# A change to a kernel

A Trainium2 kernel in Tile. Each change is traced through the code before it is run; then its result is given, and at the end why.

## The inputs

From the reference program:

~~~python
D_MODEL = 1024
BATCH = 1
SEQ = 128
DEPTH = 1
DEC_BATCH = 1
DEC_SEQ = 2048
PAST_LEN = 128
GRID_W = 64
N_HEADS = 4
HEAD_DIM = 64
V_DIM = 2 * HEAD_DIM
QK_WIDTH = N_HEADS * 2 * HEAD_DIM
ATTN_WIDTH = N_HEADS * V_DIM
CONV_WIDTH = D_MODEL - ATTN_WIDTH
CONV_K = 3
IN_WIDTH = 2 * QK_WIDTH + ATTN_WIDTH + 3 * CONV_WIDTH
D_FF = -(-8 * D_MODEL // (3 * 256)) * 256
ROPE_THETA = 10000.0
Q_BLOCK = 128
EPS = 1e-6
ATTN_SCALE = HEAD_DIM ** -0.5
kernel_name = "hybrid_diffattn_shortconv_dit_step"
_drawn_inputs = setup_inputs
def setup_inputs(seed: int = 0) -> dict:
    key = jax.random.key(seed)
    ks = jax.random.split(key, 24)
    f32 = jnp.float32
    nrm = lambda k, s, sc: jax.random.normal(k, s, f32) * sc
    gain = lambda k, s: 1.0 + 0.1 * jax.random.normal(k, s, f32)
    return {
        "x_prompt": nrm(ks[0], (BATCH, SEQ, D_MODEL), 1.0),
        "x_sample": nrm(ks[1], (DEC_BATCH, DEC_SEQ, D_MODEL), 1.0),
        "cache_k": nrm(ks[2], (DEC_BATCH, DEPTH, PAST_LEN, N_HEADS, 2 * HEAD_DIM), 1.0),
        "cache_v": nrm(ks[3], (DEC_BATCH, DEPTH, PAST_LEN, N_HEADS, V_DIM), 1.0),
        "c": nrm(ks[4], (DEC_BATCH, D_MODEL), 1.0),
        "c_ctx": nrm(ks[5], (D_MODEL,), 1.0),
        "w_ada": nrm(ks[6], (DEPTH, D_MODEL, 6 * D_MODEL), 0.5 * D_MODEL ** -0.5),
        "b_ada": nrm(ks[7], (DEPTH, 6 * D_MODEL), 0.02),
        "g_attn_pre": gain(ks[8], (DEPTH, D_MODEL)),
        "g_attn_post": gain(ks[9], (DEPTH, D_MODEL)),
        "g_ffn_pre": gain(ks[10], (DEPTH, D_MODEL)),
        "g_ffn_post": gain(ks[11], (DEPTH, D_MODEL)),
        "w_in": nrm(ks[12], (DEPTH, D_MODEL, IN_WIDTH), D_MODEL ** -0.5),
        "conv_w": nrm(ks[13], (DEPTH, CONV_K, CONV_WIDTH), CONV_K ** -0.5),
        "conv_b": nrm(ks[14], (DEPTH, CONV_WIDTH), 0.02),
        "lambda_q1": nrm(ks[15], (DEPTH, HEAD_DIM), 0.1),
        "lambda_k1": nrm(ks[16], (DEPTH, HEAD_DIM), 0.1),
        "lambda_q2": nrm(ks[17], (DEPTH, HEAD_DIM), 0.1),
        "lambda_k2": nrm(ks[18], (DEPTH, HEAD_DIM), 0.1),
        "g_subln": gain(ks[19], (DEPTH, V_DIM)),
        "w_out": nrm(ks[20], (DEPTH, D_MODEL, D_MODEL), D_MODEL ** -0.5),
        "w_ffn_in": nrm(ks[21], (DEPTH, D_MODEL, 2 * D_FF), D_MODEL ** -0.5),
        "w_ffn_out": nrm(ks[22], (DEPTH, D_FF, D_MODEL), D_FF ** -0.5),
    }
def setup_inputs(seed=0):
    import zlib
    import numpy as np
    out = dict(_drawn_inputs(seed))
    spreads = {}
    factors = {'cache_k': 8.0,
     'cache_v': 8.0,
     'conv_b': 27.271,
     'lambda_q1': 7.626,
     'lambda_k1': 8.0,
     'lambda_q2': 8.0,
     'lambda_k2': 200.0,
     'g_subln': 3.471}
    for name, (base, spread) in spreads.items():
        noise = np.random.default_rng([zlib.crc32(name.encode()), seed]).standard_normal(out[name].shape)
        drawn = base * np.exp(spread * noise) if base else spread * noise
        out[name] = __import__('jax').numpy.asarray(drawn.astype(out[name].dtype))
    for name, factor in factors.items():
        out[name] = (out[name] * factor).astype(out[name].dtype)
    return out
~~~

## The kernel

This version passes the check below. Parts that the changes do not touch are left out, as marked.

~~~python
from contextlib import ExitStack
import concourse.bass as bass
import concourse.tile as tile
from concourse import mybir
from concourse.masks import make_identity
from concourse._compat import with_exitstack
F32 = mybir.dt.float32
F32R = mybir.dt.float32r
AF = mybir.ActivationFunctionType
ALU = mybir.AluOpType
AX = mybir.AxisListType
PSUM = bass.MemoryType.PSUM
DRAM = bass.MemoryType.DRAM
P = 128
D = 1024
KT = 8
NLAT = 2048
NT = 16
NALL = 2176
NH = 4
FF = 2816
NF = 22
EPS = 1e-6
SCALE = 0.125
ONE_MINUS_LI = 0.8
LI = 0.2
KC = ((0, 436), (436, 436), (872, 436), (1308, 436), (1744, 432))
SUB = 384
POOLW = 960
RATE = (670, 1500)
CHUNK = ((0, 1, 2, 8, 3), (4, 5, 6, 7))
@with_exitstack
def layer(ctx, tc, x_prompt, x_sample, cache_k, cache_v, cond, w_ada, b_ada, gcol, grow,
# ... lines 34 to 36 left out
    V, S, G, T = nc.vector, nc.scalar, nc.gpsimd, nc.tensor
    const = ctx.enter_context(tc.tile_pool(name="const", bufs=1))
    dram = ctx.enter_context(tc.tile_pool(name="dram", bufs=1, space=DRAM))
    ident = const.tile([P, P], F32, name="ident")
    make_identity(nc, ident)
    identr = const.tile([P, P], F32R, name="identr")
    V.tensor_copy(identr, ident)
    mhalf = const.tile([P, 2], F32, name="mhalf")
    V.memset(mhalf, -0.5)
    mone = const.tile([P, 2], F32, name="mone")
    V.memset(mone, -1.0)
    ud = [dram.tile([2, P, KT, 256], F32, name=f"ud{i}") for i in range(9)]
    kd = [dram.tile([NH, 2, P, w], F32, name=f"kd{w}") for w in (1792, 384)]
    kpd = dram.tile([NH, 2, P, P], F32, name="kpd")
    qd = [dram.tile([NH, 2, 64, 2, 256], F32, name=f"qd{i}") for i in range(9)]
    vd = dram.tile([18, P, NH, 256], F32, name="vd")
    mixh = [dram.tile([NH, 2, P, 256], F32, name=f"mixh{i}") for i in range(9)]
    mixc = dram.tile([4, 2, P, NALL], F32, name="mixc")
    x2d = [dram.tile([P, D], F32, name=f"x2d{i}") for i in range(17)]
    u2d = [dram.tile([2, P, KT, P], F32, name=f"u2d{i}") for i in range(8)]
    ggd = dram.tile([2, 2, P, D], F32, name="ggd")
    def dma(out, in_):
        out, in_ = (x.bitcast(F32) if x.dtype == F32R else x for x in (out, in_))
        nc.sync.dma_start(out, in_)
    def split(h, l, src, eng=None):
        S.copy(h, src)
        (eng or V).tensor_tensor(l, src, h.bitcast(F32), op=ALU.subtract)
    def rsqrt_mean(pool, ss, n, width, name, eng=None):
        r = pool.tile([P, width], F32, tag=name, name=name, bufs=2)
        (eng or V).tensor_scalar(r, ss, 1.0 / n, EPS, op0=ALU.mult, op1=ALU.add)
        G.tensor_tensor(r, r, mhalf[:, :width], op=ALU.pow)
        return r
    gc = const.tile([P, 2, KT], F32, name="gc")
    dma(gc, gcol)
    modc = const.tile([P, 4, 2, KT], F32, name="modc")
    cw = const.tile([P, 4, 4], F32, name="cw")
    g08 = const.tile([P, P], F32, name="g08")
    sel = const.tile([5, 2], F32, name="sel")
    selb = const.tile([5, 2, P], F32, name="selb")
    neglam = const.tile([P, 1], F32, name="neglam")
    r2s = const.tile([P, 17], F32, name="r2s")
    cm = const.tile([P, KT, 4], F32R, name="cm")
    def pool(name, **kw):
        st = ExitStack()
        return st, st.enter_context(tc.tile_pool(name=name, reuse_waits="tile", **{"bufs": 1, **kw}))
    x_wq, wp = pool("wqv", side="left")
    x_p1, p1 = pool("p1", side="left")
    x_wk, wk = pool("wk", side="right")
    x_ad, ad = pool("ad0", side="right")
    x_psu, psu = pool("psu", space=PSUM, bufs=2)
    x_psk, psk = pool("psk", space=PSUM, bufs=2)
    x_psq, psq = pool("psq", space=PSUM, bufs=3)
    x_psm, psm = pool("psm", space=PSUM)
    iv = ident[0:5, 0:5]
    V.tensor_tensor(sel, iv[:, 0:2], iv[:, 2:4], op=ALU.add)
    V.tensor_scalar(sel, sel, iv[:, 4:5], None, op0=ALU.add)
    V.tensor_copy(selb, sel.unsqueeze(2).to_broadcast([5, 2, P]))
    cs = ad.tile([P, KT, 2], F32, name="cs")
    dma(cs, cond)
    S.activation(cs, cs, AF.Silu)
    split(cm[:, :, 0:2], cm[:, :, 2:4], cs)
    def ada(blk, ring):
        ps = psm.tile([P, 512], F32, tag="psm", name="adaps")
        nk = 4 if ring == 3 else 2
        for kk in range(8 // nk):
            raw = ad.tile([P, nk * 256], F32, tag="raw", name="raw", bufs=3)
            dma(raw, w_ada[blk, :, kk * nk * 256:(kk + 1) * nk * 256])
            ah = ad.tile([P, nk * 256], F32R, tag="ah", name="ah", bufs=2)
            al = ad.tile([P, nk * 256], F32R, tag="al", name="al", bufs=2)
            with tc.high_priority(offset=400):
                split(ah, al, raw)
                for j in range(nk):
                    kt = nk * kk + j
                    T.matmul(ps[0:4, 0:256], cm[:, kt, :], ah[:, j * 256:(j + 1) * 256],
                             start=(kt == 0), stop=False)
                    T.matmul(ps[0:4, 0:256], cm[:, kt, :], al[:, j * 256:(j + 1) * 256],
                             start=False, stop=(kt == 7))
        m = ad.tile([5, 256], F32, tag="mrow", name="mrow", bufs=2)
        dma(m[4:5, :], b_ada[blk:blk + 1, :])
        S.copy(m[0:4, :], ps[0:4, 0:256])
        return m, ps
    def ada_cols(blk, i, kt, ring=2):
        m, ps = ada(blk, ring)
        with tc.high_priority(offset=400):
            for j in range(2):
                T.matmul(ps[:, 256 + 2 * j:258 + 2 * j], m[:, j * P:(j + 1) * P], sel, start=True, stop=True)
            V.tensor_copy(modc[:, i + 1, :, kt], ps[:, 256:258])
            V.tensor_scalar(modc[:, i, :, kt], ps[:, 258:260], 1.0, None, op0=ALU.add)
            V.tensor_scalar(modc[:, i, :, kt], modc[:, i, :, kt], gc[:, i // 2, kt:kt + 1], None, op0=ALU.mult)
    def ada_gate(blk, which, quarter):
        m, ps = ada(blk, 2)
        cols = slice(quarter * 256, quarter * 256 + 256)
        gr = ad.tile([P, 256], F32, tag="gr", name="gr")
        dma(gr, grow[which:which + 1, cols].rearrange("a b -> (a b)").partition_broadcast(P))
        with tc.high_priority(offset=400):
            for c in range(2):
                T.matmul(ps[:, c * 256:c * 256 + 256], selb[:, c, :], m, start=True, stop=True)
            go = ad.tile([P, 2, 256], F32, tag="go", name="go")
            V.tensor_tensor(go, ps.rearrange("p (c w) -> p c w", c=2), gr.unsqueeze(1).to_broadcast([P, 2, 256]),
                            op=ALU.mult)
            dma(ggd[which, :, :, cols].rearrange("c p w -> p c w"), go)
    wh, wl = {}, {}
    def qkv_weights(kt, js):
        raw = ad.tile([P, 2, 512], F32, tag="rawq", name="rawq", bufs=3)
        dma(raw[:, :len(js)], w_qkv[kt][:, js[0]:js[-1] + 1])
        for n, j in enumerate(js):
            pw = wk if j == 1 else wp
            h = pw.tile([P, 512], F32R, name=f"wh{j}_{kt}")
            l = pw.tile([P, 512], F32R, name=f"wl{j}_{kt}")
            split(h, l, raw[:, n, :], G)
            wh[j, kt], wl[j, kt] = h, l
    def norm_rows(src):
        xt = p1.tile([P, D], F32, tag="xt", name="xt", bufs=4)
        dma(xt, src)
        junk = p1.tile([P, D], F32, tag="junk", name="junk")
        ss = p1.tile([P, 1], F32, tag="ss", name="ss", bufs=2)
        S.activation(junk, xt, AF.Square, accum_out=ss)
        r = rsqrt_mean(p1, ss, D, 1, "rr")
        G.tensor_scalar(xt, xt, r, 1.0, op0=ALU.mult, op1=ALU.mult)
        return xt
    def group_rows(gi):
        if gi == 8:
            return [norm_rows(x_prompt)]
        return [norm_rows(x_sample[(2 * gi + i) * P:(2 * gi + i + 1) * P, :]) for i in range(2)]
    def u_part(xs, gi, kk, between=None):
        n, c = len(xs), int(gi == 8)
        w = n * P
        up = psu.tile([P, 512], F32, tag="psu", name="up")
        ut = p1.tile([P, 2, 256], F32, tag="ut", name="ut", bufs=2)
        h = p1.tile([P, 2, 256], F32R, tag="uh", name="uh", bufs=6)
        l = p1.tile([P, 2, 256], F32R, tag="ul", name="ul", bufs=6)
        for a in range(2):
            kt = 2 * kk + a
            for i in range(n):
                T.transpose(up[:, a * 256 + i * P:a * 256 + (i + 1) * P],
                            xs[i][:, kt * P:(kt + 1) * P], ident)
            V.tensor_scalar(ut[:, a, :w], up[:, a * 256:a * 256 + w],
                            modc[:, 0, c, kt:kt + 1], modc[:, 1, c, kt:kt + 1],
                            op0=ALU.mult, op1=ALU.add)
            if between:
                split(h[:, a, :w], l[:, a, :w], ut[:, a, :w])
                between(kt, h[:, a, :], l[:, a, :])
        if not between:
            split(h[:, :, :w], l[:, :, :w], ut[:, :, :w])
        dma(ud[gi][0, :, 2 * kk:2 * kk + 2, :w], h[:, :, :w])
        dma(ud[gi][1, :, 2 * kk:2 * kk + 2, :w], l[:, :, :w])
        return [(h[:, a, :], l[:, a, :]) for a in range(2)]
    def qkv_mm(pq, u, i, j, kt):
        sl = slice(i * P, (i + 1) * P)
        T.matmul(pq, u[kt][0][:, sl], wh[j, kt], start=(kt == 0), stop=False)
        T.matmul(pq, u[kt][0][:, sl], wl[j, kt], start=False, stop=False)
        T.matmul(pq, u[kt][1][:, sl], wh[j, kt], start=False, stop=(kt == 7))
    def stack(st_list, dst, flip):
        n = len(st_list)
        for a in range(4):
            tp = psk.tile([P, 512], F32, tag="psk", name="tp")
            tv = tp.rearrange("p (m t) -> p m t", m=2)
            for m in range(2):
                for i, st in enumerate(st_list):
                    T.transpose(tp.bitcast(F32R)[:, m * 256 + i * P:m * 256 + (i + 1) * P],
                                st[:, 2 * a + m, :], identr)
            o = p1b.tile([P, 2, 256], F32R, tag="sto", name="sto", bufs=2)
            if a % 2 == flip:
                S.copy(o[:, :, :n * P], tv[:, :, :n * P])
            else:
                V.tensor_copy(o[:, :, :n * P], tv[:, :, :n * P])
            dst(a, o, n * P)
    def heads_split(src):
        st = p1b.tile([P, 8, P], F32R, tag="st", name="st", bufs=3)
        sv = src.rearrange("p (m d) -> p m d", m=8)
        split(st[:, :, 0:64], st[:, :, 64:128], sv)
        return st
    def v_split(src, kt):
        vt = p1b.tile([P, NH, 256], F32R, tag="vt", name="vt")
        sv = src.rearrange("p (h d) -> p h d", h=NH)
        split(vt[:, :, 0:128], vt[:, :, 128:256], sv)
        dma(vd[kt], vt)
    def k_store(cols):
        def f(a, o, n):
            part, c0 = (kd[0], cols) if cols < 1792 else (kd[1], cols - 1792)
            dma(part[a, :, :, c0:c0 + n].rearrange("m p t -> p m t"), o[:, :, :n])
        return f
    def q_store(i):
        def f(a, o, n):
            for s in range(2):
                dma(qd[i][a, s, :, :, :n], o[s * 64:(s + 1) * 64, :, :n])
        return f
    def kp_store(a, o, n):
        dma(kpd[a].rearrange("m p t -> p m t"), o[:, :, :n])
    def rotated(pq, rt, i):
        t1 = p1b.tile([P, 512], F32, tag="t1", name="t1", bufs=2)
        t2 = p1b.tile([P, 512], F32, tag="t2", name="t2")
# ... lines 229 to 237 left out
        G.tensor_tensor(t1, t1, t2, op=ALU.add)
        return t1
    def qkv_out(pq, gi, i, j, rt, sts):
        if gi == 8 and j > 0:
            so = p1b.tile([P, 512], F32, tag="t1", name="so", bufs=2)
            V.tensor_copy(so, pq)
            dma(state_k if j == 1 else state_v, so)
        if j == 2:
            v_split(pq, 2 * gi + i if gi < 8 else 17)
        else:
            sts.append(heads_split(pq if gi == 8 else rotated(pq, rt, i)))
    def out_stack(gi, j, sts):
        if j == 0:
            stack(sts, q_store(gi), 0)
        elif j == 1:
            stack(sts, k_store(gi * 256) if gi < 8 else kp_store, 1)
    u = {0: {}}
    pq0 = {(i, 1): psk.tile([P, 512], F32, tag="psk", name="pq0") for i in range(2)}
    for i in range(2):
        pq0[i, 0] = psq.tile([P, 512], F32, tag="psq", name="pq0")
    ada_cols(0, 0, 0, 3)
    xs = group_rows(0)
    qkv_weights(0, (0, 1))
    def follow(kt, h, l):
        u[0][kt] = (h, l)
        if kt < 7:
            ada_cols(kt + 1, 0, kt + 1, 3)
            qkv_weights(kt + 1, (0, 1))
        for (i, j), pq in pq0.items():
            qkv_mm(pq, u[0], i, j, kt)
    for kk in range(4):
        u_part(xs, 0, kk, follow)
    for kt in range(KT):
        qkv_weights(kt, (2,))
    x_ad.close()
    x_ad, ad = pool("ad1", side="right")
    x_pb, p1b = pool("p1b", side="left")
    lt = ad.tile([P, 4, 64], F32, name="lt")
    dma(lt, lams.partition_broadcast(P))
    V.tensor_tensor(lt[:, 0:2, :], lt[:, 0:4:2, :], lt[:, 1:4:2, :], op=ALU.mult)
    ls = ad.tile([P, 2], F32, name="ls")
# ... lines 279 to 284 left out
    V.tensor_scalar(g08, g08, ONE_MINUS_LI, None, op0=ALU.mult)
    V.tensor_scalar(ls[:, 0:1], neglam, 0.0, None, op0=ALU.mult)
    V.tensor_scalar(g08, g08, ls[:, 0:1], None, op0=ALU.add)
    def qkv_group(gi, mid):
        n = 1 if gi == 8 else 2
        rt = None
        if gi < 8:
            rt = p1.tile([P, 2, 2, 64], F32, tag="rt", name="rt", bufs=2)
            dma(rt, rope[gi])
        for j in (1, 0, 2):
            sts = []
            for i in range(n):
                if gi == 0 and j < 2:
                    pq = pq0[i, j]
                else:
                    pq = psq.tile([P, 512], F32, tag="psq", name="pq")
                    for kt in range(KT):
                        qkv_mm(pq, u[gi], i, j, kt)
                qkv_out(pq, gi, i, j, rt, sts)
            mid[j]()
            out_stack(gi, j, sts)
            if j == 1 and "k" in mid:
                mid["k"]()
    def cached():
        ck = p1b.tile([P, 512], F32, tag="t1", name="ck", bufs=2)
        dma(ck, cache_k)
        stack([heads_split(ck)], k_store(NLAT), 0)
        cv = p1b.tile([P, 512], F32, tag="t1", name="cv", bufs=2)
        dma(cv, cache_v)
        v_split(cv, 16)
    hb = {}
    def heads_begin():
        nonlocal x_pk, pk, x_fw, pfw
        x_wk.close()
        x_pk, pk = pool("pk", side="right")
        x_fw, pfw = pool("pfw", side="right")
        hb["q"] = load_q(0, 0, 256)
        hb["k"] = load_keys(0)
        bcx_weights(0)
    def load_q(h, i, w):
        qt = pk.tile([P, 2, 2, 256], F32R, tag="qt", name="qt", bufs=2)
        src = qd[i][h, :, :, :, :w].rearrange("s d m t -> d s m t")
        for s in range(2):
            for r in range(2):
                dma(qt[r * 64:(r + 1) * 64, s, :, :w], src[:, s])
        return qt
    def load_keys(h):
        km = []
        for m in range(2):
            kt_ = pk.tile([P, NALL], F32R, tag="km", name="km", bufs=3)
            dma(kt_[:, :1792], kd[0][h, m])
            dma(kt_[:, 1792:], kd[1][h, m])
            km.append(kt_)
        kp = pk.tile([P, 2, P], F32R, tag="kp", name="kp")
        dma(kp, kpd[h].rearrange("m p t -> p m t"))
        return km, kp
    wb = {}
    x_pk = pk = x_fw = pfw = None
    def bcx_weights(g):
        for m in (1, 2, 0):
            h = pfw.tile([P, KT, P], F32R, tag=f"bh{m}", name="bh")
            l = pfw.tile([P, KT, P], F32R, tag=f"bl{m}", name="bl")
            for kk in range(2):
                raw = pfw.tile([P, 4, P], F32, tag="braw", name="braw")
                dma(raw, w_bcx[g, :, m, 4 * kk:4 * kk + 4])
                split(h[:, 4 * kk:4 * kk + 4], l[:, 4 * kk:4 * kk + 4], raw)
            wb[m] = (h, l)
    order = [0, 1, 2, 8, 3, 4, 5, 6, 7]
    ada_work = [lambda k=k: ada_cols(8 + k, 2, k) for k in range(8)]
    ada_work += [lambda k=k: ada_gate(16 + k, k // 4, k % 4) for k in range(8)]
    rows = {}
    for n, gi in enumerate(order):
        nxt = order[n + 1] if n < 8 else None
        def rows_step():
            if nxt is not None:
                rows[nxt] = group_rows(nxt)
            if n < 6 and ada_work:
                ada_work.pop(0)()
        def part_step(a):
            if nxt is not None:
                u.setdefault(nxt, [])
                for kk in (0, 1) if a == 0 else (2, 3):
                    u[nxt] += u_part(rows[nxt], nxt, kk)
            if n < 6 and ada_work:
                ada_work.pop(0)()
        steps = {1: rows_step, 0: lambda: part_step(0), 2: lambda: part_step(1)}
        if nxt is None:
            steps["k"] = heads_begin
        qkv_group(gi, steps)
        if n == 0:
            cached()
        if n == 6:
            x_ad.close()
    for x in (x_psm, x_psq, x_psk, x_psu, x_pb, x_p1, x_wq):
        x.close()
    x_pa, pa = pool("pa", side="left")
    x_fu, pf = pool("pfu", side="right")
    x_pss, pss = pool("pss", space=PSUM, bufs=3, side="left")
# ... lines 383 to 386 left out
    def e_tile():
        ecount[0] += 1
        if x_fu is not None and ecount[0] % 6 == 0:
            return pf.tile([P, NALL], F32, tag="e", name="e")
        return pa.tile([P, NALL], F32, tag="e", name="e", bufs=5)
    def softmaxes(qt, nq, km, kcs):
        nk = sum(n for _, n in kcs)
        sm = pa.tile([P, 2, 2], F32, tag="sm", name="sm", bufs=3)
        r = pa.tile([P, 2, 2], F32, tag="r", name="r", bufs=3)
        out = []
        for t in range(nq):
            e = []
            for m in range(2):
                et = e_tile()
                mx = pa.tile([P, 5], F32, tag="mx", name="mx", bufs=4)
                for ci, (k0, n) in enumerate(kcs):
                    ps = pss.tile([P, 512], F32, tag="s", name="s")
# ... lines 404 to 410 left out
                nm = pa.tile([P, 1], F32, tag="nm", name="nm", bufs=4)
# ... lines 412 to 415 left out
            wt = pa.tile([P, 1], F32, tag="wt", name="wt", bufs=3)
# ... lines 417 to 426 left out
    def values(h, i, ar, vts, nkt):
# ... lines 428 to 430 left out
        o = pso.tile([P, 256], F32, tag="o", name="o")
        todo = []
        def products(k0, nn, ah, al):
            for j in range(nn):
                k = k0 + j
                vh, vl = vts[k][:, 0:128], vts[k][:, 128:256]
                T.matmul(o[:, :w], vh, ah[:, j, :w], start=(k == 0), stop=False)
                T.matmul(o[:, :w], vl, ah[:, j, :w], start=False, stop=False)
                T.matmul(o[:, :w], vh, al[:, j, :w], start=False, stop=(k == nkt - 1))
        for k0 in range(0, nkt, 2):
            nn = min(2, nkt - k0)
            tp = pst.tile([P, 2, 256], F32, tag="t", name="t")
# ... lines 443 to 445 left out
            ah = pa.tile([P, 2, 256], F32R, tag="ath", name="ath", bufs=3)
            al = pa.tile([P, 2, 256], F32R, tag="atl", name="atl", bufs=3)
# ... lines 448 to 458 left out
        ot = pa.tile([P, 256], F32, tag="ot", name="ot", bufs=2)
        S.copy(ot[:, :w], o[:, :w])
        oc = pa.tile([P, 2, 2, P], F32R, tag="oc", name="oc", bufs=2)
        def normed():
            tq = pst.tile([P, 2, 256], F32, tag="t", name="tq")
            for t in range(nq):
                T.transpose(tq[:, 0, t * P:(t + 1) * P], ot[:, t * P:(t + 1) * P], ident)
            on = pa.tile([P, 2, P], F32, tag="on", name="on", bufs=2)
            S.copy(on[:, :nq], tq[:, 0, :w].rearrange("p (t d) -> p t d", t=nq))
            ss = pa.tile([P, 2], F32, tag="oss", name="oss", bufs=2)
            junk = pa.tile([P, P], F32, tag="ojunk", name="ojunk")
# ... lines 470 to 477 left out
        def stored():
            tm = pst.tile([P, 2, 256], F32, tag="t", name="tm")
            for s in range(2):
                for t in range(nq):
                    T.transpose(tm.bitcast(F32R)[:, s, t * P:(t + 1) * P], oc[:, s, t, :], identr)
            mt = pa.tile([P, 2, 256], F32R, tag="mt", name="mt")
            S.copy(mt[:, :, :w], tm[:, :, :w])
            dma(mixh[i][h, :, :, :w].rearrange("s p t -> p s t"), mt[:, :, :w])
        post.extend([normed, stored])
    carry = {}
    def bcx_load(ci):
        uts = []
        w = 256 if ci < 7 else 384
        for kk in range(4):
            parts = [pf.tile([P, 2, 384], F32R, tag=f"fu{s}", name="fu", bufs=5) for s in range(2)]
            for s, x in enumerate(parts):
                dma(x[:, :, :256], ud[ci][s, :, 2 * kk:2 * kk + 2, :])
                if ci == 7:
                    dma(x[:, :, 256:], ud[8][s, :, 2 * kk:2 * kk + 2, :P])
            uts += [[x[:, a, :w] for x in parts] for a in range(2)]
        return uts
    def bcx(g, ci, uts):
        w = 256 if ci < 7 else 384
        segs = [(ci, 0, 256)] + [(8, 256, P)] * (ci == 7)
        def gemm(out, m):
            h, l = wb[m]
            for kt in range(KT):
                if kt and kt % 2 == 0:
                    yield 6 * w
                T.matmul(out, h[:, kt, :], uts[kt][0], start=(kt == 0), stop=False)
                T.matmul(out, h[:, kt, :], uts[kt][1], start=False, stop=False)
                T.matmul(out, l[:, kt, :], uts[kt][0], start=False, stop=(kt == 7))
        def bank(name):
            return psf.tile([P, 2, 256], F32, tag="f", name=name).rearrange("p a t -> p (a t)")
# ... lines 512 to 516 left out
        cs_ = pf.tile([P, 384], F32, tag="cs", name="cs_")
        S.copy(cs_[:, :w], pc[:, :w])
        zs = []
        for tok, c0, n in segs:
            z = pf.tile([P, 260], F32, tag="z", name="z", bufs=3)
# ... lines 522 to 534 left out
        for tok, c0, n in segs:
            bt = pf.tile([P, 260], F32, tag="bt", name="bt", bufs=3)
# ... lines 537 to 543 left out
        for (tok, c0, n), z, bt in zip(segs, zs, bts):
            n += tok >= 7
            y = pf.tile([P, 260], F32, tag="y", name="y")
            y2 = pf.tile([P, 260], F32, tag="y2", name="y2")
# ... lines 548 to 552 left out
            mo = pf.tile([P, 2, 260], F32R, tag="mo", name="mo")
# ... lines 554 to 558 left out
    def load_values(h):
        vts = []
        for k in range(18):
            vt = pa.tile([P, 256], F32R, tag="vv", name="vv", bufs=19)
            dma(vt, vd[k, :, h, :])
            vts.append(vt)
        return vts
    def t4(name):
        return prow.tile([P, D], F32, tag="t4", name=name, bufs=4)
    woh, wol = [], []
    def out_weights():
        for kt in range(KT):
            raw = t4("wr")
            dma(raw, w_out[kt * P:(kt + 1) * P, :])
            h = po.tile([P, D], F32R, name=f"woh{kt}")
            l = po.tile([P, D], F32R, name=f"wol{kt}")
            split(h, l, raw)
            woh.append(h)
            wol.append(l)
    gg = None
    proj = [(gi, i) for gi in order for i in range(1 if gi == 8 else 2)]
    def projected(idx, bank):
        nonlocal gg
        gi, i = proj[idx]
        lat = gi < 8
        ti = 2 * gi + i
        if idx == 0 or gi == 8 or proj[idx - 1][0] == 8:
            gg = prow.tile([P, D], F32, tag="gg", name="gg")
            dma(gg, ggd[0, 0 if lat else 1])
        xr, tt = t4("xr"), t4("tt")
        dma(xr, x_sample[ti * P:(ti + 1) * P, :] if lat else x_prompt)
        mx = pk.tile([P, NALL], F32R, tag="km", name="mixt", bufs=3)[:, :2048].rearrange("p (k t) -> p k t", t=P)
        c0 = ti * P if lat else NLAT
        dma(mx[:, 0:8], mixh[gi][:, :, :, i * P:(i + 1) * P].rearrange("k s p t -> p (k s) t"))
        dma(mx[:, 8:16], mixc[:, :, :, c0:c0 + P].rearrange("k s p t -> p (k s) t"))
        ss = const.tile([P, 2], F32, tag="ss", name="ss", bufs=2)
# ... lines 595 to 607 left out
        r = const.tile([P, 1], F32, tag="rr", name="rr", bufs=2)
        V.tensor_scalar(r, ss[:, 0:1], ss[:, 1:2], EPS, op0=ALU.add, op1=ALU.add)
        G.tensor_tensor(r, r, mhalf[:, :1], op=ALU.pow)
        V.scalar_tensor_tensor(tt, tt, r, gg, op0=ALU.mult, op1=ALU.mult)
        V.tensor_tensor(tt, tt, xr, op=ALU.add)
        dma(x2d[ti], tt)
        ss2 = const.tile([P, 1], F32, tag="ss2", name="ss2", bufs=2)
        S.activation(xr, tt, AF.Square, scale=1.0 / 32, accum_out=ss2)
        V.tensor_scalar(ss2, ss2, EPS, None, op0=ALU.add)
        G.tensor_tensor(r2s[:, ti:ti + 1], ss2, mhalf[:, :1], op=ALU.pow)
        yield 3 * 512
    def psf_bank():
        return psf.tile([P, 2, 256], F32, tag="f", name="psx").rearrange("p a t -> p (a t)")
    def late_bank():
        nb[0] += 1
        if nb[0] % 3 < 2:
            return psf_bank()
        return pso.tile([P, 512], F32, tag="o", name="psx")
# ... lines 626 to 651 left out
    def pump():
        nonlocal credit
        credit += RATE[x_fu is None]
        while credit > 0:
            with tc.issue_after(marks[-1]) if marks else ExitStack():
                c = next(todo)
            if not c:
                credit = 0.0
                break
            credit -= c
# ... lines 662 to 670 left out
        lat = i < 8
# ... lines 672 to 690 left out
    def u2_tiles():
        for si in range(3):
            for s in range(2):
                u2[s, si] = pu.tile([P, KT, SUB], F32R, tag=f"u2{s}{si}", name=f"u2{s}{si}")
# ... lines 695 to 698 left out
        for kk in range(2):
# ... lines 700 to 707 left out
    def pst_bank():
        return pst.tile([P, 2, 256], F32, tag="t", name="up2").rearrange("p a t -> p (a t)")
    def build_kept(j):
        si, off = (j * P) // SUB, (j * P) % SUB
        def out(kk, ut):
            h, l = (u2[s, si][:, 4 * kk:4 * kk + 4, off:off + P] for s in range(2))
            split(h, l, ut)
        build(chunks[0][j], extra.tile([P, D], F32, tag="row", name="row", bufs=2), pst_bank,
              lambda: extra.tile([P, 512], F32, tag="t2", name="ut2", bufs=2), out)
# ... lines 717 to 726 left out
    def wi_tiles(src):
        raw = t4("raw4")
        dma(raw, src)
        hl = pk.tile([P, NALL], F32R, tag="km", name="wi", bufs=3)
        h, l = hl[:, :D], hl[:, D:2 * D]
        split(h, l, raw)
        return h, l
# ... lines 734 to 743 left out
    ggf = prow.tile([P, D], F32, tag="gg", name="ggf")
    dma(ggf, ggd[1, 0])
    wo = {}
    nwo = [0]
    def t2(name):
        return pwb.tile([P, 512], F32, tag="t2", name=name, bufs=2)
    def build_spilled(j):
        def out(kk, ut):
            h, l = t2("u2h").bitcast(F32R).rearrange("p (a t) -> p a t", t=P), ut.bitcast(F32R)
            S.copy(h, ut)
            V.tensor_tensor(l, ut, h.bitcast(F32), op=ALU.subtract)
            dma(u2d[j][0, :, 4 * kk:4 * kk + 4], h)
            dma(u2d[j][1, :, 4 * kk:4 * kk + 4], l)
        build(chunks[1][j], pwb.tile([P, D], F32, tag="x2", name="row", bufs=1),
              lambda: psg.tile([P, 512], F32, tag="gu"[j % 2], name="up2"), lambda: t2("ut2"), out)
    def wo_tiles(f):
        raw = t4("rawo")
        dma(raw, w_fo[f * P:(f + 1) * P, :])
        for b in range(2):
            nwo[0] += 1
            hl = (pk if nwo[0] % 2 else pwb).tile([P, 2, 512], F32R, tag="qt", name="wo", bufs=2)
            h, l = hl[:, 0], hl[:, 1]
            split(h, l, raw[:, b * 512:(b + 1) * 512])
            wo[f, b] = (h, l)
    for ch in range(2):
        tiles = chunks[ch]
        ntok = len(tiles) * P
        subs = [(s, min(SUB, ntok - s)) for s in range(0, ntok, SUB)]
        acc = [pb.tile([P, D], F32, tag=f"acc{i}", name=f"acc{i}") for i in range(len(tiles))]
        hid = {}
        def up_unit(f, wg, wu, si):
            s0, n = subs[si]
            pss_ = []
            for tag, (h, l) in (("g", wg), ("u", wu)):
                ps = psg.tile([P, 512], F32, tag=tag, name="psg")
# ... lines 779 to 789 left out
            hh = pb.tile([P, SUB], F32R, tag="hh", name="hh", bufs=8)
            hl = pb.tile([P, SUB], F32R, tag="hl", name="hl", bufs=8)
            split(hh[:, :n], hl[:, :n], sg[:, :n])
            hid[f, si] = (hh, hl)
        def down_unit(f0, i, first, last):
            si, off = (i * P) // SUB, (i * P) % SUB
            ps = psy.tile([P, 2, 512], F32, tag="y", name="psy")
            for fi, f in enumerate((f0, f0 + 1)):
                hh, hl = (t_[:, off:off + P] for t_ in hid[f, si])
                for b in range(2):
                    woh_, wol_ = wo[f, b]
                    T.matmul(ps[:, b, :], hh, woh_, start=(fi == 0), stop=False)
                    T.matmul(ps[:, b, :], hh, wol_, start=False, stop=False)
                    T.matmul(ps[:, b, :], hl, woh_, start=False, stop=(fi == 1))
            pf_ = ps.rearrange("p b w -> p (b w)")
            a = acc[i]
            if first:
                V.tensor_copy(a, pf_)
            elif not last:
                V.tensor_tensor(a, pf_, a, op=ALU.add)
            else:
                end = ch == 1 and i == len(tiles) - 1
                cuts = [slice(0, 512), slice(512, D)] if end else [slice(0, D)]
                ti = tiles[i]
                x2 = t4("x2") if i % 3 else pwb.tile([P, D], F32, tag="x2", name="x2", bufs=1)
                dma(x2, x2d[ti])
                gg = ggf
                if ti == 16:
                    gg = t4("gg8")
                    dma(gg, ggd[1, 1])
                ss = const.tile([P, 2], F32, tag="ss", name="ss", bufs=2)
                for n, c in enumerate(cuts):
                    V.tensor_tensor(a[:, c], pf_[:, c], a[:, c], op=ALU.add)
                    S.activation(pf_[:, c], a[:, c], AF.Square, scale=1.0 / 32, accum_out=ss[:, n:n + 1])
                r = const.tile([P, 1], F32, tag="rr", name="rr", bufs=2)
                V.tensor_scalar(r, ss[:, 0:1], ss[:, 1:2] if end else 0.0, EPS, op0=ALU.add, op1=ALU.add)
                G.tensor_tensor(r, r, mhalf[:, :1], op=ALU.pow)
                y = y_prompt if ti == 16 else y_sample[ti * P:(ti + 1) * P, :]
                for c in cuts:
                    V.scalar_tensor_tensor(a[:, c], a[:, c], r, gg[:, c], op0=ALU.mult, op1=ALU.mult)
                    (V if ch and i > 4 else G).tensor_tensor(a[:, c], a[:, c], x2[:, c], op=ALU.add)
                    dma(y[:, c], a[:, c])
        downs = []
        for f in range(NF):
# ... lines 834 to 838 left out
            for si in range(len(subs)):
# ... lines 840 to 845 left out
                if final and si > 0:
                    for d in nxt[3 * si - 3:3 * si]:
# ... lines 848 to 850 left out
            if f % 2 == 1:
                downs = nxt
        downs = downs[3 * len(subs) - 3:]
        if ch == 0:
# ... lines 855 to 863 left out
def kernel(**inputs):
# ... lines 865 to 877 left out
    rope = np.ascontiguousarray(rope.reshape(8, 2, P, 2, 64).transpose(0, 2, 1, 3, 4))
    def cols(v, n):
        return v.reshape(n, P).T
    def blocks(w):
        r = w.shape[0]
        m = w.reshape(r, 6, D)
        pairs = [m[:, 3 * f:3 * f + 2].reshape(r, 2, KT, P).transpose(2, 0, 1, 3).reshape(KT, r, 256) for f in range(2)]
        gates = [m[:, 3 * f + 2].reshape(r, 4, 256).transpose(1, 0, 2) for f in range(2)]
        b = np.concatenate(pairs + gates)
        if r == 1:
            return b.reshape(24, 256)
        return b.reshape(24, KT, P, 256).transpose(0, 2, 1, 3).reshape(24, P, KT * 256)
    arrays = {
        "x_prompt": a["x_prompt"][0],
        "x_sample": a["x_sample"][0],
        "cache_k": a["cache_k"].reshape(P, 512),
        "cache_v": a["cache_v"].reshape(P, 512),
        "cond": np.stack([a["c"][0], a["c_ctx"]], axis=-1).reshape(KT, P, 2).transpose(1, 0, 2),
        "w_ada": blocks(a["w_ada"][0]),
        "b_ada": blocks(a["b_ada"]),
        "gcol": np.stack([cols(a["g_attn_pre"][0], KT), cols(a["g_ffn_pre"][0], KT)], axis=1),
        "grow": np.stack([a["g_attn_post"][0], a["g_ffn_post"][0]]),
        "w_qkv": w_in[:, :1536].reshape(KT, P, 3, 512),
        "w_bcx": w_in[:, 1536:].reshape(KT, P, 3, 4, P).transpose(3, 1, 2, 0, 4),
        "convc": np.concatenate([a["conv_w"][0], a["conv_b"]], axis=0).reshape(4, 4, P).transpose(2, 1, 0),
# ... lines 903 to 914 left out
    args = [nc.dram_tensor(k, v.shape, mybir.dt.from_np(v.dtype), kind="ExternalInput").ap() for k, v in arrays.items()]
    args += [nc.dram_tensor(f"out_{k}", s, F32, kind="ExternalOutput").ap() for k, s in outs.items()]
# ... lines 917 to 926 left out
~~~

## The check

Each version is built for the chip and then run in the instruction-level simulator with its race detector on. The run must end, and the outputs must be finite and agree with the reference within bounds. A version can fail by a data race, a semaphore race, a deadlock, NaN or inf, wrong values, a read of memory that it has not written, or a refusal by the build. The simulator fills memory that was never written with NaN and refuses most reads of bytes that still belong to an earlier tile. Tile gives a tile its slot at its first write; tiles of one tag take their slots in the order in which the code first writes them, while other ready work may be reordered; a deadlock over slots is found when the kernel is built. The race detector takes semaphore waits and drains, with what follows from them, as order. Queue order serves between TensorE's matmuls and transposes, except in the row-tile case below; on another engine it does not order a compute instruction's write after an earlier compute instruction's read, whatever the distance. It also counts as data races, when nothing orders them, two engines on one PSUM bank and 32-partition quadrant, reads included; two matmuls from different row tiles of one tiling mode into one bank and quadrant; and two Pool instructions in which different Q7 cores both read or both write the same 16 partitions, the cores being counted from each operand's start partition. A wait on an engine's compute instruction covers its earlier compute instructions. Most reads of SBUF or PSUM bytes last written under another tensor's name are refused, padding included.

## Change 1, to the kernel above

~~~diff
--- before.py
+++ after.py
@@ -6,6 +6,7 @@
 from concourse._compat import with_exitstack
 F32 = mybir.dt.float32
 F32R = mybir.dt.float32r
+BF16 = mybir.dt.bfloat16
 AF = mybir.ActivationFunctionType
 ALU = mybir.AluOpType
 AX = mybir.AxisListType
@@ -27,10 +28,11 @@
 KC = ((0, 436), (436, 436), (872, 436), (1308, 436), (1744, 432))
 SUB = 384
 POOLW = 960
+RAWS, PER, FIRST = 6, 2, "VG"
 RATE = (670, 1500)
 CHUNK = ((0, 1, 2, 8, 3), (4, 5, 6, 7))
 @with_exitstack
-def layer(ctx, tc, x_prompt, x_sample, cache_k, cache_v, cond, w_ada, b_ada, gcol, grow,
+def layer(ctx, tc, x_prompt, x_sample, cache_k, cache_v, cond, w_ada, b_ada, gcol,
           w_qkv, w_bcx, convc, lams, g_subln, w_out, w_fi, w_fo, rope,
           y_prompt, y_sample, state_k, state_v):
     nc = tc.nc
@@ -54,10 +56,12 @@
     mixc = dram.tile([4, 2, P, NALL], F32, name="mixc")
     x2d = [dram.tile([P, D], F32, name=f"x2d{i}") for i in range(17)]
     u2d = [dram.tile([2, P, KT, P], F32, name=f"u2d{i}") for i in range(8)]
-    ggd = dram.tile([2, 2, P, D], F32, name="ggd")
+    ggd = dram.tile([4, D], F32, name="ggd")
     def dma(out, in_):
         out, in_ = (x.bitcast(F32) if x.dtype == F32R else x for x in (out, in_))
-        nc.sync.dma_start(out, in_)
+        with tc.issue_after(behind[0]) if behind else ExitStack():
+            return nc.sync.dma_start(out, in_).ins
+    behind = []
     def split(h, l, src, eng=None):
         S.copy(h, src)
         (eng or V).tensor_tensor(l, src, h.bitcast(F32), op=ALU.subtract)
@@ -66,75 +70,76 @@
         (eng or V).tensor_scalar(r, ss, 1.0 / n, EPS, op0=ALU.mult, op1=ALU.add)
         G.tensor_tensor(r, r, mhalf[:, :width], op=ALU.pow)
         return r
-    gc = const.tile([P, 2, KT], F32, name="gc")
+    gc = const.tile([P, 4, KT], F32, name="gc")
     dma(gc, gcol)
     modc = const.tile([P, 4, 2, KT], F32, name="modc")
     cw = const.tile([P, 4, 4], F32, name="cw")
     g08 = const.tile([P, P], F32, name="g08")
-    sel = const.tile([5, 2], F32, name="sel")
-    selb = const.tile([5, 2, P], F32, name="selb")
     neglam = const.tile([P, 1], F32, name="neglam")
     r2s = const.tile([P, 17], F32, name="r2s")
-    cm = const.tile([P, KT, 4], F32R, name="cm")
     def pool(name, **kw):
         st = ExitStack()
         return st, st.enter_context(tc.tile_pool(name=name, reuse_waits="tile", **{"bufs": 1, **kw}))
     x_wq, wp = pool("wqv", side="left")
     x_p1, p1 = pool("p1", side="left")
     x_wk, wk = pool("wk", side="right")
+    x_cb, cbp = pool("cbp", side="right")
     x_ad, ad = pool("ad0", side="right")
     x_psu, psu = pool("psu", space=PSUM, bufs=2)
     x_psk, psk = pool("psk", space=PSUM, bufs=2)
-    x_psq, psq = pool("psq", space=PSUM, bufs=3)
-    x_psm, psm = pool("psm", space=PSUM)
-    iv = ident[0:5, 0:5]
-    V.tensor_tensor(sel, iv[:, 0:2], iv[:, 2:4], op=ALU.add)
-    V.tensor_scalar(sel, sel, iv[:, 4:5], None, op0=ALU.add)
-    V.tensor_copy(selb, sel.unsqueeze(2).to_broadcast([5, 2, P]))
-    cs = ad.tile([P, KT, 2], F32, name="cs")
-    dma(cs, cond)
-    S.activation(cs, cs, AF.Silu)
-    split(cm[:, :, 0:2], cm[:, :, 2:4], cs)
-    def ada(blk, ring):
-        ps = psm.tile([P, 512], F32, tag="psm", name="adaps")
-        nk = 4 if ring == 3 else 2
-        for kk in range(8 // nk):
-            raw = ad.tile([P, nk * 256], F32, tag="raw", name="raw", bufs=3)
-            dma(raw, w_ada[blk, :, kk * nk * 256:(kk + 1) * nk * 256])
-            ah = ad.tile([P, nk * 256], F32R, tag="ah", name="ah", bufs=2)
-            al = ad.tile([P, nk * 256], F32R, tag="al", name="al", bufs=2)
-            with tc.high_priority(offset=400):
-                split(ah, al, raw)
-                for j in range(nk):
-                    kt = nk * kk + j
-                    T.matmul(ps[0:4, 0:256], cm[:, kt, :], ah[:, j * 256:(j + 1) * 256],
-                             start=(kt == 0), stop=False)
-                    T.matmul(ps[0:4, 0:256], cm[:, kt, :], al[:, j * 256:(j + 1) * 256],
-                             start=False, stop=(kt == 7))
-        m = ad.tile([5, 256], F32, tag="mrow", name="mrow", bufs=2)
-        dma(m[4:5, :], b_ada[blk:blk + 1, :])
-        S.copy(m[0:4, :], ps[0:4, 0:256])
-        return m, ps
-    def ada_cols(blk, i, kt, ring=2):
-        m, ps = ada(blk, ring)
+    x_psq, psq = pool("psq", space=PSUM, bufs=4)
+    cb = cbp.tile([P, 2, D], F32, name="cb")
+    bc = p1.tile([P, 48], F32, name="bc")
+    mc = p1.tile([P, 48, 2], F32, name="mc")
+    gates = p1.tile([P, 2, 2, KT], F32, name="gates")
+    for c in range(2):
+        dma(cb[:, c, :], cond[c].partition_broadcast(P))
+        S.activation(cb[:, c, :], cb[:, c, :], AF.Silu)
+    first = {}
+    def ada_load(b):
+        raw = ad.tile([P, D], F32, tag="raw", name="raw", bufs=RAWS if b < 16 else 4)
+        first[b] = dma(raw, w_ada[b])
+        return raw
+    def ada_sum(b, raw, c, eng):
+        if eng is V:
+            junk = cbp.tile([P, D], BF16, tag="jv", name="jv")
+            V.scalar_tensor_tensor(junk, raw, 1.0, cb[:, c, :], op0=ALU.mult, op1=ALU.mult,
+                                   accum_out=mc[:, b, c:c + 1])
+        else:
+            prod = cbp.tile([P, D], F32, tag="prod", name="prod", bufs=1)
+            G.tensor_tensor(prod, raw, cb[:, c, :], op=ALU.mult)
+            S.activation(prod, prod, AF.Copy, accum_out=mc[:, b, c:c + 1])
+    def ada_cols(i, kt, cs):
+        b = 8 * i + 2 * kt
+        V.tensor_scalar(modc[:, i + 1, cs, kt], mc[:, b, cs], bc[:, b:b + 1], None, op0=ALU.add)
+        V.tensor_scalar(modc[:, i, cs, kt], mc[:, b + 1, cs], bc[:, b + 1:b + 2], 1.0, op0=ALU.add, op1=ALU.add)
+        V.tensor_scalar(modc[:, i, cs, kt], modc[:, i, cs, kt], gc[:, i // 2, kt:kt + 1], None, op0=ALU.mult)
+    def ada_first(kt):
+        raws = [ada_load(2 * kt + j) for j in range(2)]
         with tc.high_priority(offset=400):
             for j in range(2):
-                T.matmul(ps[:, 256 + 2 * j:258 + 2 * j], m[:, j * P:(j + 1) * P], sel, start=True, stop=True)
-            V.tensor_copy(modc[:, i + 1, :, kt], ps[:, 256:258])
-            V.tensor_scalar(modc[:, i, :, kt], ps[:, 258:260], 1.0, None, op0=ALU.add)
-            V.tensor_scalar(modc[:, i, :, kt], modc[:, i, :, kt], gc[:, i // 2, kt:kt + 1], None, op0=ALU.mult)
-    def ada_gate(blk, which, quarter):
-        m, ps = ada(blk, 2)
-        cols = slice(quarter * 256, quarter * 256 + 256)
-        gr = ad.tile([P, 256], F32, tag="gr", name="gr")
-        dma(gr, grow[which:which + 1, cols].rearrange("a b -> (a b)").partition_broadcast(P))
-        with tc.high_priority(offset=400):
-            for c in range(2):
-                T.matmul(ps[:, c * 256:c * 256 + 256], selb[:, c, :], m, start=True, stop=True)
-            go = ad.tile([P, 2, 256], F32, tag="go", name="go")
-            V.tensor_tensor(go, ps.rearrange("p (c w) -> p c w", c=2), gr.unsqueeze(1).to_broadcast([P, 2, 256]),
-                            op=ALU.mult)
-            dma(ggd[which, :, :, cols].rearrange("c p w -> p c w"), go)
+                ada_sum(2 * kt + j, raws[j], 0, V)
+            ada_cols(0, kt, slice(0, 1))
+        for j in range(2):
+            ada_sum(2 * kt + j, raws[j], 1, V if FIRST[j] == "V" else G)
+        ada_cols(0, kt, slice(1, 2))
+    def ada_later(b):
+        raw = ada_load(b)
+        ada_sum(b, raw, 0, V)
+        ada_sum(b, raw, 1, G)
+        if b < 32:
+            if b % 2:
+                ada_cols(2, (b - 16) // 2, slice(0, 2))
+            return
+        which, k = divmod(b - 32, KT)
+        V.tensor_scalar(gates[:, which, :, k], mc[:, b, :], bc[:, b:b + 1], gc[:, 2 + which, k:k + 1],
+                        op0=ALU.add, op1=ALU.mult)
+        if b == 47:
+            ps = psu.tile([P, 512], F32, tag="psu", name="gt")
+            T.transpose(ps[:32, :P], gates.rearrange("p w c k -> p (w c k)"), ident)
+            gt = p1.tile([32, P], F32, name="gt")
+            S.copy(gt, ps[:32, :P])
+            dma(ggd.rearrange("w (k n) -> (w k) n", n=P), gt)
     wh, wl = {}, {}
     def qkv_weights(kt, js):
         raw = ad.tile([P, 2, 512], F32, tag="rawq", name="rawq", bufs=3)
@@ -148,7 +153,7 @@
     def norm_rows(src):
         xt = p1.tile([P, D], F32, tag="xt", name="xt", bufs=4)
         dma(xt, src)
-        junk = p1.tile([P, D], F32, tag="junk", name="junk")
+        junk = p1.tile([P, D], BF16, tag="junk", name="junk")
         ss = p1.tile([P, 1], F32, tag="ss", name="ss", bufs=2)
         S.activation(junk, xt, AF.Square, accum_out=ss)
         r = rsqrt_mean(p1, ss, D, 1, "rr")
@@ -255,18 +260,20 @@
     pq0 = {(i, 1): psk.tile([P, 512], F32, tag="psk", name="pq0") for i in range(2)}
     for i in range(2):
         pq0[i, 0] = psq.tile([P, 512], F32, tag="psq", name="pq0")
-    ada_cols(0, 0, 0, 3)
+    ada_first(0)
+    dma(bc, b_ada)
     xs = group_rows(0)
     qkv_weights(0, (0, 1))
     def follow(kt, h, l):
         u[0][kt] = (h, l)
         if kt < 7:
-            ada_cols(kt + 1, 0, kt + 1, 3)
+            ada_first(kt + 1)
             qkv_weights(kt + 1, (0, 1))
         for (i, j), pq in pq0.items():
             qkv_mm(pq, u[0], i, j, kt)
     for kk in range(4):
         u_part(xs, 0, kk, follow)
+    behind.append(first[13])
     for kt in range(KT):
         qkv_weights(kt, (2,))
     x_ad.close()
@@ -350,32 +357,35 @@
                 split(h[:, 4 * kk:4 * kk + 4], l[:, 4 * kk:4 * kk + 4], raw)
             wb[m] = (h, l)
     order = [0, 1, 2, 8, 3, 4, 5, 6, 7]
-    ada_work = [lambda k=k: ada_cols(8 + k, 2, k) for k in range(8)]
-    ada_work += [lambda k=k: ada_gate(16 + k, k // 4, k % 4) for k in range(8)]
+    ada_work = list(range(16, 48))
     rows = {}
     for n, gi in enumerate(order):
         nxt = order[n + 1] if n < 8 else None
         def rows_step():
             if nxt is not None:
                 rows[nxt] = group_rows(nxt)
-            if n < 6 and ada_work:
-                ada_work.pop(0)()
+            for b in ada_work[:PER]:
+                ada_later(b)
+            del ada_work[:PER]
         def part_step(a):
             if nxt is not None:
                 u.setdefault(nxt, [])
                 for kk in (0, 1) if a == 0 else (2, 3):
                     u[nxt] += u_part(rows[nxt], nxt, kk)
-            if n < 6 and ada_work:
-                ada_work.pop(0)()
+            for b in ada_work[:PER]:
+                ada_later(b)
+            del ada_work[:PER]
         steps = {1: rows_step, 0: lambda: part_step(0), 2: lambda: part_step(1)}
         if nxt is None:
             steps["k"] = heads_begin
         qkv_group(gi, steps)
+        behind.clear()
         if n == 0:
             cached()
         if n == 6:
             x_ad.close()
-    for x in (x_psm, x_psq, x_psk, x_psu, x_pb, x_p1, x_wq):
+            x_cb.close()
+    for x in (x_psq, x_psk, x_psu, x_pb, x_p1, x_wq):
         x.close()
     x_pa, pa = pool("pa", side="left")
     x_fu, pf = pool("pfu", side="right")
@@ -584,7 +594,7 @@
         ti = 2 * gi + i
         if idx == 0 or gi == 8 or proj[idx - 1][0] == 8:
             gg = prow.tile([P, D], F32, tag="gg", name="gg")
-            dma(gg, ggd[0, 0 if lat else 1])
+            dma(gg, ggd[0 if lat else 1].partition_broadcast(P))
         xr, tt = t4("xr"), t4("tt")
         dma(xr, x_sample[ti * P:(ti + 1) * P, :] if lat else x_prompt)
         mx = pk.tile([P, NALL], F32R, tag="km", name="mixt", bufs=3)[:, :2048].rearrange("p (k t) -> p k t", t=P)
@@ -742,7 +752,7 @@
     x_psg, psg = pool("psg", space=PSUM, side="left", bufs=2)
     x_psy, psy = pool("psy", space=PSUM, side="right", bufs=2)
     ggf = prow.tile([P, D], F32, tag="gg", name="ggf")
-    dma(ggf, ggd[1, 0])
+    dma(ggf, ggd[2].partition_broadcast(P))
     wo = {}
     nwo = [0]
     def t2(name):
@@ -816,7 +826,7 @@
                 gg = ggf
                 if ti == 16:
                     gg = t4("gg8")
-                    dma(gg, ggd[1, 1])
+                    dma(gg, ggd[3].partition_broadcast(P))
                 ss = const.tile([P, 2], F32, tag="ss", name="ss", bufs=2)
                 for n, c in enumerate(cuts):
                     V.tensor_tensor(a[:, c], pf_[:, c], a[:, c], op=ALU.add)
@@ -843,14 +853,14 @@
                         down_unit(*d)
                 if final and ch == 0 and si == len(subs) - 1:
                     wi0 = [wi_tiles(w_fi[0, :, m]) for m in range(2)]
-                if final and si > 0:
-                    for d in nxt[3 * si - 3:3 * si]:
+                if final and si == 1:
+                    for d in nxt[:5]:
                         down_unit(*d)
             if ch == 0 and f % 2 and 0 <= f // 2 - 1 < 8:
                 build_spilled(f // 2 - 1)
             if f % 2 == 1:
                 downs = nxt
-        downs = downs[3 * len(subs) - 3:]
+        downs = downs[5:]
         if ch == 0:
             u2_tiles()
             for j in range(8):
@@ -879,24 +889,19 @@
     def cols(v, n):
         return v.reshape(n, P).T
     def blocks(w):
-        r = w.shape[0]
-        m = w.reshape(r, 6, D)
-        pairs = [m[:, 3 * f:3 * f + 2].reshape(r, 2, KT, P).transpose(2, 0, 1, 3).reshape(KT, r, 256) for f in range(2)]
-        gates = [m[:, 3 * f + 2].reshape(r, 4, 256).transpose(1, 0, 2) for f in range(2)]
-        b = np.concatenate(pairs + gates)
-        if r == 1:
-            return b.reshape(24, 256)
-        return b.reshape(24, KT, P, 256).transpose(0, 2, 1, 3).reshape(24, P, KT * 256)
+        m = w.reshape(w.shape[0], 6, KT, P)
+        order = [(3 * f + j, k) for f in range(2) for k in range(KT) for j in range(2)]
+        order += [(3 * f + 2, k) for f in range(2) for k in range(KT)]
+        return np.stack([m[:, j, k].T for j, k in order])
     arrays = {
         "x_prompt": a["x_prompt"][0],
         "x_sample": a["x_sample"][0],
         "cache_k": a["cache_k"].reshape(P, 512),
         "cache_v": a["cache_v"].reshape(P, 512),
-        "cond": np.stack([a["c"][0], a["c_ctx"]], axis=-1).reshape(KT, P, 2).transpose(1, 0, 2),
+        "cond": np.stack([a["c"][0], a["c_ctx"]]),
         "w_ada": blocks(a["w_ada"][0]),
-        "b_ada": blocks(a["b_ada"]),
-        "gcol": np.stack([cols(a["g_attn_pre"][0], KT), cols(a["g_ffn_pre"][0], KT)], axis=1),
-        "grow": np.stack([a["g_attn_post"][0], a["g_ffn_post"][0]]),
+        "b_ada": blocks(a["b_ada"])[:, :, 0].T,
+        "gcol": np.stack([cols(a[k][0], KT) for k in ("g_attn_pre", "g_ffn_pre", "g_attn_post", "g_ffn_post")], axis=1),
         "w_qkv": w_in[:, :1536].reshape(KT, P, 3, 512),
         "w_bcx": w_in[:, 1536:].reshape(KT, P, 3, 4, P).transpose(3, 1, 2, 0, 4),
         "convc": np.concatenate([a["conv_w"][0], a["conv_b"]], axis=0).reshape(4, 4, P).transpose(2, 1, 0),
~~~

### Trace

1. Hunks in order.
- Adds `BF16`, `RAWS, PER, FIRST = 6, 2, "VG"`, drops `grow`.
- `ggd` becomes `[4, D]`; `dma` returns `.ins` and is issued behind `behind[0]`.
- `gc` grows to `[P,4,KT]`; `sel`, `selb`, `cm`, `psm` go; SBUF pool `cbp` (right side) is new; `psq` goes to 4 banks; new tiles `cb`, `bc`, `mc`, `gates`, `gt`, tags `jv`, `prod`; the ada matmuls become `accum_out` sums; one transpose uses tag `psu`.
- `junk` in `norm_rows` becomes bf16.
- `ada_first(kt)`, `dma(bc, b_ada)`, `behind.append(first[13])`.
- `ada_work` is blocks 16..47, two per step; `x_cb.close()` at `n == 6`.
- Three `ggd` reads become row broadcasts.
- Final down units: `nxt[:5]` at `si == 1`, then `downs[5:]`.
- Host layouts of `cond`, `w_ada`, `b_ada`, `gcol`.

2. Host layout. `blocks` returns `[48, P, r]`; block `b` holds 128 output columns on partitions and the 1024 contraction elements along the row. For f=0, `b = 2k+j`; for f=1, `b = 16+2k+j`; gates at `32+8f+k`. `ada_cols` uses `b = 8*i + 2*kt`: i=0 gives 0..14, i=2 gives 16..30, with `b` the shift and `b+1` the scale, as in the old pairs. `b_ada` becomes `[128, 48]`, the shape of `bc`. The indices agree.

3. Gates. `gates[:, which, :, k]` is (sum + bias) times `gc[:, 2+which, k]`, the post gains. The transpose of `p (w c k)` gives row `16w+8c+k`; `ggd` viewed as `(w k) n` has row `8*W+k` with `W = 2*which+c`. So rows 0,1 are attention latent/context and 2,3 are FFN latent/context, matching `ggd[0 if lat else 1]`, `ggd[2]`, `ggd[3]`. All 32 rows are written at `b == 47`, long before `projected`.

4. Coverage of `ada_work`. Three steps per group, two blocks each: n=0 takes 16..21, n=2 takes 28..33, n=4 takes 40..45, n=5 takes 46, 47 in `rows_step`. The list is empty before `x_ad.close()` and `x_cb.close()` at n=6. `modc[:, 0:2, 1, :]` is finished by `ada_first(7)`, before group 8 is built at n=2.

5. Who writes `bc` before its first read? The program order is:
`ada_first(0)` then `dma(bc, b_ada)`.
Inside `ada_first(0)`: `ada_cols(0, kt, slice(0, 1))` with `b = 0` issues
`V.tensor_scalar(modc[:, i + 1, cs, kt], mc[:, b, cs], bc[:, b:b + 1], None, op0=ALU.add)`
and then reads `bc[:, 1:2]`; `ada_cols(0, 0, slice(1, 2))` reads both columns again. `bc = p1.tile([P, 48], F32, name="bc")` only declares the tile. Between that line and `ada_first(0)` stand the `cb` loads, the function definitions and the `pq0` declarations; none writes `bc`. The only writer in the diff is `dma(bc, b_ada)`, traced after four reads.

6. Can the scheduler mend this? Dependencies come from the traced access history. The four reads have no earlier writer, so no wait on the DMA is generated for them; the DMA is a write after those reads and is made to follow them. The reads therefore see bytes that `bc` never received, on every schedule. A tile gets its slot at its first write, so at those reads `bc` also has no written slot. In the simulator the bytes are fresh memory of the left pool `p1`, NaN-filled or refused as unwritten. If let through, NaN would enter `modc[:, 0:2, :, 0]`, then `ut` at kt=0, and every q/k/v product. For kt=1..7 the reads follow the DMA and are sound. The old code loaded the bias inside `ada` before use, and that ordering left with the removed block.

7. PSUM. Banks: `psu` 2, `psk` 2, `psq` 4, total 8; formerly 2+2+3+1. The `gt` tile on tag `psu` is allocated in `rows_step` at n=5, written by TensorE and read by `S.copy` alone, then freed; no `up` tile is held open across it. The fp32 transpose writes 32 partitions by 128 columns, inside one bank.

8. Slots of tag `raw` in `ad0`, 6 buffers. Each `ada_first` takes two, whose readers need only `cb`, `mc`, `jv` and `prod`. `prod` with one buffer: GpSimd writes, ScalarE rewrites in place with the accumulator, and the next GpSimd write waits on the release. No cycle forms. In `ad1` every block has `b >= 16`, so `bufs=4` is uniform. `behind[0]` is the load of block 13, issued in `follow(5)`; later DMAs merely queue after it, and it depends on none of them. `behind` is defined directly after `dma`, before `dma(gc, gcol)`.

9. Operands. `G.tensor_tensor(prod, raw, cb[:, c, :])` is all SBUF from partition 0, legal for GpSimd. The VectorE `scalar_tensor_tensor` has two SBUF inputs starting in quadrant 0, a bf16 SBUF output and an fp32 accumulator. The Trainium skill, "ScalarE: Activation LUTs", gives ACTIVATE an accumulator output and warns that Copy gets special operand handling only in the companion table page; whether the builder accepts Copy with `accum_out` or a bf16 `junk` beside it, the Trainium skill does not say, and nothing is concluded from it. `mc` columns are each written once, by one engine, before their read.

10. SBUF. `ad0` before: raw 12 KiB, ah 8, al 8, mrow 2, rawq 12, about 42 KiB. After: raw 24, rawq 12, plus `cbp` with cb 8, jv 2, prod 4, total 50 KiB; `junk` saves 2 KiB, `selb` 1 KiB, new `p1` tiles add about 1.2 KiB. Net growth is near 6 KiB. The rest: `wp` 64, `wk` 32, `p1` xt 16, uh 12, ul 12, ut 4, junk 2, rt 2, small 1.5, const about 2.5: with 50 this makes about 198 KiB against roughly 208. In the `ad1` phase `rawq` is gone (raw 16, cbp 14, lt 1, against the old 2+... 6+4+4+2+1+2+1 = 20 KiB), growth 11 KiB less 3 saved; `p1b` adds t1 4, t2 2, st 12, sto 4, vt 4 = 26 KiB, giving 64+32+49.5+2.5+31+26 = 205 KiB, or 209,920 bytes against about 212,800. It fits by a small margin on these rounded figures.

11. Pool closing: right side opens `wk`, `cbp`, `ad`; `ad` closes, then `cbp` at n=6, then `wk` at n=8, in stack order.

12. Down units. Chunk 0 has 9 tiles, 3 subs; chunk 1 has 8 tiles, subs 384, 384, 256. At the final `f`, `si == 1`, unit 3 and 4 read `hid[f, 1]`. The lines that place `up_unit` relative to this block are left out (834 to 845). If `up_unit(si=1)` precedes it, units 0..4 are served and `downs[5:]` covers the rest with none lost; the old code ran only units of `si-1`, so this stays unproven.

13. Weighing. The read of `bc` at kt=0 ahead of its only write is certain on every schedule and is met in the first instructions of the kernel. Possible build refusals (the tight SBUF total, accumulator forms, a read of a tile that has no slot yet) would come earlier but are not established by the printed lines. The forecast is a failure by a read of unwritten memory, with NaN or a build refusal as the other faces of the same fault.

Verdict before the run: it reads memory that it has not written, or goes out of bounds (chance of passing: 4 in 100).

### Result

The version read memory that it had not written, or went out of bounds.

~~~text
RuntimeError: Attempt to read data for sbuf tensor bc_161 (id: 17) accessed memory that's uninitialized
~~~

## Trying a fix

Steps 5 and 6 found this: the message names sbuf tensor `bc_161` as uninitialized, the tile whose only write, `dma(bc, b_ada)`, is traced after `ada_first(0)`. The load must be traced first; swapping these two lines serves all four early reads and keeps everything else.

~~~diff
--- before.py
+++ after.py
@@ -261,6 +261,6 @@
     for i in range(2):
         pq0[i, 0] = psq.tile([P, 512], F32, tag="psq", name="pq0")
+    dma(bc, b_ada)
     ada_first(0)
-    dma(bc, b_ada)
     xs = group_rows(0)
     qkv_weights(0, (0, 1))
~~~

With the load traced first, every read of `bc` waits for it, and all 48 columns are filled by that one transfer. No tile or byte is added, and the failing version was already built, so slots and space mostly held. The remaining risk is a fault hidden behind this early stop: a down unit reading `hid[f, 1]` at `si == 1` past left-out lines, a race in the new accumulator forms, or wrong values. These look less likely than a pass. Chance of passing: 87 in 100.

The patched version passed the check.

The pass confirms that `bc` is now loaded before it is read, and that the rest of the change holds in the check; the patched version was not run on a chip. The patch cures the fault and takes back no part of the change. The only order it adds is the wait that the early reads need. Placing the load directly after the declaration of `bc` would serve as well.

## Why change 1 failed

The rule that decides the case comes from the traced order together with the check's text: a read traced before a tile's first write has no writer to wait on, and the simulator refuses most reads of bytes that were never written.

Before the change, each call of `ada` loaded its own bias row with `dma(m[4:5, :], b_ada[blk:blk + 1, :])`, ahead of the matmul that read `m`.

A chip would be harmed as well (not run): the Trainium skill, "Trainium Architecture — The Big Picture", states that engines synchronize only through semaphores. The early reads wait on no load of `bc`, and the DMA is made to follow them, so they would take whatever SBUF held as the bias for `modc[:, 0:2, :, 0]`.

The trace in hindsight. The forecast was right. Step 5 decided it, with the correct count of four reads, and step 6 showed that no schedule mends it. Of the outcomes that step 6 left open, the run shows the simulator refusing the read, not passing NaN on. Step 9 is loose in its source for Copy: the operand handling is on the page "ScalarE activation tables: per-element evaluation and per-set limits". The first result already settles the build doubts of steps 9, 10 and 13, since the failing version was built and reached the simulator. Step 12 left the down units unproven behind left-out lines; the patched version keeps `nxt[:5]` and `downs[5:]` and passes, so they are sound in the check.

To carry over. When a change adds a tile or moves a load, for example by replacing a per-block load with one shared tile loaded once, find the first read of the tile in trace order, including reads inside helper functions, and check that the write of those bytes is traced before that read.
